# A change to a kernel

A Trainium2 kernel in raw Bass. Each change is traced through the code before it is run; then its result is given, and at the end why.

## The inputs

From the reference program:

~~~python
D_MODEL = 1024
BATCH = 1
SEQ = 1024
DEPTH = 1
D_MIX = D_MODEL
N_MIXERS = 4
GROUP_WIDTH = D_MIX // N_MIXERS
HEAD_DIM = 64
EPS = 1e-6
MASK_VALUE = -1e30
FOX_HEADS = GROUP_WIDTH // HEAD_DIM
FOX_BLOCK = 128
SSD_HEADS = GROUP_WIDTH // HEAD_DIM
SSD_GROUPS = 2
SSD_STATE = 64
SSD_CONV = 4
SSD_CHUNK = 128
SSD_CONV_DIM = GROUP_WIDTH + 2 * SSD_GROUPS * SSD_STATE
GLA_HEADS = 4
GLA_KEY_DIM = GROUP_WIDTH // 2
GLA_HEAD_K = GLA_KEY_DIM // GLA_HEADS
GLA_HEAD_V = GROUP_WIDTH // GLA_HEADS
GLA_GATE_RANK = 16
GLA_TAU = 16.0
GLA_CHUNK = 64
HGRN_HEADS = 4
HGRN_EXPAND = 64
HGRN_FDIM = HGRN_HEADS * HGRN_EXPAND
HGRN_HEAD_V = GROUP_WIDTH // HGRN_HEADS
HGRN_CHUNK = 16
N_MEM = 256
XA_HEADS = 4
XA_HEAD_DIM = D_MODEL // XA_HEADS
D_FF = 256 * ((8 * D_MODEL // 3 + 255) // 256)
FFN_CONV = 3
D_IN = sum(IN_SPLITS)
kernel_name = 'hybrid_fox_ssd_gla_hgrn2_block'
~~~

The reference program's inputs, by name, type and shape:

~~~text
x: float32 [1, 1024, 1024]
mem: float32 [1, 256, 1024]
ln_mix: float32 [1, 1024]
w_in: float32 [1, 1024, 3352]
w_out: float32 [1, 1024, 1024]
fox_f_bias: float32 [1, 4]
fox_qn: float32 [1, 64]
fox_kn: float32 [1, 64]
fox_on: float32 [1, 64]
ssd_conv_w: float32 [1, 4, 512]
ssd_conv_b: float32 [1, 512]
ssd_dt_bias: float32 [1, 4]
ssd_a_log: float32 [1, 4]
ssd_d: float32 [1, 4]
ssd_norm: float32 [1, 256]
gla_w_g2: float32 [1, 16, 128]
gla_b_g2: float32 [1, 128]
gla_norm: float32 [1, 64]
hgrn_lb_logits: float32 [1, 256]
hgrn_norm: float32 [1, 64]
ln_xattn: float32 [1, 1024]
mem_norm: float32 [1024]
xa_wq: float32 [1, 1024, 1024]
xa_wkv: float32 [1, 1024, 2048]
xa_wo: float32 [1, 1024, 1024]
xa_qn: float32 [1, 256]
xa_kn: float32 [1, 256]
ln_ffn: float32 [1, 1024]
ffn_w_up: float32 [1, 1024, 5632]
ffn_conv_w: float32 [1, 3, 2816]
ffn_conv_b: float32 [1, 2816]
ffn_w_down: float32 [1, 2816, 1024]
~~~

## The kernel

This version passes the check below. Parts that the changes do not touch are left out, as marked.

~~~python
from contextlib import ExitStack
import concourse.bass as bass
from concourse import mybir
F32 = mybir.dt.float32
F32R = mybir.dt.float32r
ACT = mybir.ActivationFunctionType
ALU = mybir.AluOpType
AX = mybir.AxisListType
P = 128
D = 1024
T = 1024
KT = D // P
NT = T // P
# ... lines 14 to 16 left out
N_MEM = 256
# ... lines 18 to 21 left out
class Phase:
# ... lines 23 to 29 left out
    def sem(self, s):
        one = self.sem_stack.enter_context(self.nc.semaphore(f"{self.name}_{s}"))
        self.sems.append(one)
        return one
    def early_sem(self, s):
        one = self.early_stack.enter_context(self.nc.semaphore(f"{self.name}_{s}"))
# ... lines 36 to 40 left out
    def sb(self, s, shape, dtype=F32):
        return self.stack.enter_context(self.nc.sbuf_tensor(f"{self.name}_{s}", shape, dtype))
    def ps(self, s, shape):
        return self.stack.enter_context(self.nc.psum_tensor(f"{self.name}_{s}", shape, F32))
# ... lines 45 to 86 left out
H0, F0, S0, G0 = 1, 9, 15, 21
PAD = 4
SW = PAD + T
SMALL, W1, A, B = 0, 1, 2, 8
MX0 = 16
SLOT_OF = [SMALL] + [B + j for j in range(8)] + [MX0 + j for j in range(6)] + [B + j for j in range(6)] + [A + j for j in range(6)]
DT_ROW, GA_ROW = 32, 64
CH_GLA, CH_HGRN = 64, 16
def spread(first, last, counts):
    out, m = [], first
    for c in counts:
        out.append((m, m + c))
# ... lines 99 to 110 stand in the diff
SSD_CONV, SSD_CHUNK = _SD[:4], _SD[4:]
KV_ITEMS = 4 * KT // 2
MEM_STATS, MEM_TR = NT - 3, NT - 2
def mixers_block(nc, cst, a, SL, MX, HH, HL, x, FCW, FCB):
    RAW, PART = 2, 2
    ident, eps, one = cst["ident"], cst["eps"], cst["one"]
    with Phase(nc, "mix") as ph:
        sem, sb = ph.sem, ph.sb
        WR = sb("wr", [P, RAW, KT, P])
        WH = sb("wh", [P, PART, KT, P], F32R)
        WL = sb("wl", [P, PART, KT, P], F32R)
        R10 = sb("scratch", [P, 2560])
        ST = sb("st", [P, NT, 3, 36])
# ... lines 124 to 136 stand in the diff
        CBS = sb("cbs", [P, 4])
        DSK = sb("dsk", [P, 2])
        WG2 = sb("wg2", [P, P])
        BG2 = sb("bg2", [P, 1])
        NM = sb("nm", [P, 32])
        SUM = sb("sum", [P, 32])
        RIN = sb("rin", [P, 32])
        BT = sb("bt", [P, P])
        INV = BT
# ... lines 146 to 152 stand in the diff
        data = lambda s: SL[:, s, PAD:SW] if s < MX0 else MX[:, s - MX0, :]
        tile = lambda s, i: data(s)[:, i * P:(i + 1) * P]
        w_loaded = [sem(f"w_loaded{i}") for i in range(RAW)]
        x_loaded = [ph.early_sem(f"x_loaded{i}") for i in range(NT)]
        made = {}
        used_before_gla = ("x_", "sm_", "hg_", "h_")
        def E(s):
            if s not in made:
                made[s] = ph.early_sem(s) if s.startswith(used_before_gla) else sem(s)
            return made[s]
        def own(eng, s):
            count = [0]
            def link(ins):
                count[0] += 1
                ins.then_inc(E(s), 1)
                eng.wait_ge(E(s), count[0])
            return link
        def two_rows(buf, slot):
            return buf[:, slot, :, :].rearrange("p a b -> p (a b)").rearrange("p (k c) -> p k c", k=2)
# ... lines 172 to 174 left out
        SC = [data(A + 2), data(A + 3), data(A + 4), data(B + 6)]
        CB = [data(A + 5), data(W1), data(MX0 + 4), data(MX0 + 5)]
        FQ, FK, FV = MX0, MX0 + 2, MX0 + 4
        PTS = [R10[:, NW * i:NW * (i + 1)] for i in range(4)]
        PAIRS = [(hp, i) for hp in range(2) for i in range(NT)]
        PIECES = [(u, c, hh) for u, (hp, i) in enumerate(PAIRS) for c in range(i // 4 + 1) for hh in range(2)]
        CUM = lambda hp: [("cum", 2 * hp + hh, h) for hh in range(2) for h in range(2)]
# ... lines 182 to 186 left out
        blocks = lambda i, g: range(4 * g, min(4 * g + 4, i + 1))
        scr = MX[:, 4:6, :].rearrange("p a b -> p (a b)")
        D_, SCD, EA = scr[:, 0:512], [scr[:, 512:1024], scr[:, 1024:1536]], scr[:, 1536:2048]
        CA, XDT, XDTE = data(W1)[:, 0:512], data(W1)[:, 512:768], data(W1)[:, 768:1024]
        CMC = [R10[:, 256 * i:256 * i + 256].rearrange("p (g t) -> p g t", g=2) for i in range(2)]
        QX = R10[:, 0:512].rearrange("p (h t) -> p h t", h=4)
        ATT = [R10[:, 512 + 512 * i:1024 + 512 * i].rearrange("p (h t) -> p h t", h=4) for i in range(2)]
# ... lines 194 to 202 stand in the diff
            for t, col in zip(places, w):
                UNITS.extend((half(data(t), h), col, ones, half(data(sq), h), half(data(rs), h)) for h in range(2))
        units((MX0 + 6, MX0 + 7), (6, 6), BO64, A + 4, A + 5)
        units((FQ, FQ + 1, FK, FK + 1), (0, 0, 1, 1), BO64, A + 2, A + 3)
        units((MX0, MX0 + 1), (2, 2), BO64, B + 6, B + 7)
        units((MX0 + 2, MX0 + 3), (3, 4), BO128, B + 6, B + 7)
        units((MX0 + 4, MX0 + 5), (5, 5), BO64, B + 6, B + 7)
        block = ph.inner.enter_context(nc.Block())
        @block.sync
        def _(sp):
            w = a["w_in"][0]
            narrow = ((0, OFF_FF, 4), (DT_ROW, OFF_DT, 4), (GA_ROW, OFF_GA, 16))
            def x_tile(i):
                sp.dma_start(MX[:, i, :], x[i * P:(i + 1) * P, :]).then_inc(x_loaded[i], 16)
# ... lines 217 to 256 left out
            for j in range(KV_ITEMS):
                n, (c, kk) = N_ITEMS + j, divmod(j, KT // 2)
                if j == 0:
                    sp.wait_ge(E("conv_out"), 4)
                    for t in range(2):
                        sp.dma_start(data(B + 6 + t), a["mem"][0, t * P:(t + 1) * P, :]).then_inc(E("mem_loaded"), 16)
# ... lines 263 to 267 left out
        def _(pool):
            link = own(pool, "pool_own")
            link(pool.memset(ident, 0.0))
            pool.affine_select(out=ident, in_=ident, compare_op=ALU.not_equal, fill=1.0, base=0,
# ... lines 272 to 277 left out
            link(pool.memset(PB[DT_ROW:64, 0:1], -1.0))
            pool.memset(WG2[:], 0.0).then_inc(E("zeroed"), 1)
            pool.memset(SL[:, :, 0:PAD], 0.0).then_inc(E("pads"), 1)
            pool.wait_ge(E("pads"), 1)
            pool.wait_ge(E("zeroed"), 1)
            pool.wait_ge(E("x_scaled"), 6)
# ... lines 284 to 291 stand in the diff
                link(pool.affine_select(out=m, in_=m, compare_op=cond, fill=fill, base=base, pattern=pattern,
# ... lines 293 to 328 stand in the diff
            for c in range(NT):
                if c >= 2:
                    pool.wait_ge(E("s_g"), c - 1)
                for g in range(2):
                    q = slice(64 * g, 64 * g + 64)
                    pool.tensor_copy(CMC[c % 2][q, g, :], tile(B + 5, c)[q, :]).then_inc(E("cmc"), 1)
                    pool.wait_ge(E("cmc"), 2 * c + g + 1)
            pool.wait_ge(E("mixed"), 3)
            pool.memset(R10[:, 512:1536], 0.0).then_inc(E("att_zero"), 1)
            pool.wait_ge(E("gla_q"), 1)
            for i in range(NT):
                if i >= 1:
                    pool.wait_ge(E("a_att"), i)
                pool.tensor_tensor(QX, tile(A, i).unsqueeze(1).to_broadcast([P, 4, P]),
                                   HM4[:].unsqueeze(2).to_broadcast([P, 4, P]), ALU.mult).then_inc(E("a_qx"), 1)
        @block.scalar
        def _(act):
            link = own(act, "act_own")
            act.preload_act_table_set(LN_EXP)
            def hi(n):
# ... lines 349 to 353 left out
                act.activation(WH[:, n % PART, :, :], WR[:, n % RAW, :, :], ACT.Copy).then_inc(E("g_hi"), 1)
            next_out = [0]
            def copy_out(upto):
                while next_out[0] < upto:
# ... lines 358 to 362 left out
                    act.activation(half(data(SLOT_OF[n]), h), gb[m % 2][:], ACT.Copy).then_inc(E("g_ev"), 1)
                    next_out[0] += 1
            def halves(m0, m1):
                for m in range(m0, m1):
                    copy_out(m)
                    if m % 2 == 0 and m >= 2:
                        hi(m // 2 + 1)
            def kv_out(c):
                for t in range(2):
                    act.wait_ge(E("g_mm"), 2 * (N_ITEMS + (c + 1) * KT // 2) - 1 + t)
                    act.activation(half(data(B + 2 * (c // 2) + t), c % 2), gb[t][:], ACT.Copy).then_inc(E("g_ev"), 1)
# ... lines 374 to 378 left out
            def memory_stats():
# ... lines 380 to 384 left out
                act.activation(MST[:, 2, :], MST[:, 1, :], ACT.Exp, scale=-0.5).then_inc(E("mem_rs"), 1)
# ... lines 386 to 395 left out
            def rstd(u):
# ... lines 397 to 400 left out
                act.activation(rs, M[4 + u % 2][:], ACT.Ln, bias=eps).then_inc(E("n_ln"), 1)
                act.wait_ge(E("n_ln"), u + 1)
                act.activation(rs, rs, ACT.Exp, scale=-0.5).then_inc(E("n_rs"), 1)
# ... lines 404 to 409 left out
            def x_stats(i):
# ... lines 411 to 416 left out
                act.activation(NST[:, 2, i:i + 1], NST[:, 1, i:i + 1], ACT.Exp, scale=-0.5).then_inc(E("x_rs"), 1)
# ... lines 418 to 430 left out
            halves(0, 3)
            copy_out(3)
            act.wait_ge(E("params"), 16 * N_PAR)
            act.activation(PB[DT_ROW:DT_ROW + 4, 2:3], PB[DT_ROW:DT_ROW + 4, 2:3], ACT.Exp).then_inc(E("sm_a"), 1)
            act.wait_ge(E("sm_abs"), 1)
            link(act.activation(MX[0:64, 6, :], MX[0:64, 4, :], ACT.Exp, scale=-1.0))
            act.activation(MX[0:64, 6, :], MX[0:64, 6, :], ACT.Ln, bias=one[0:64, :]).then_inc(E("sm_ln"), 1)
            act.wait_ge(E("sm_te"), 1)
            act.activation(MX[0:64, 4, :], MX[0:64, 4, :], ACT.Exp).then_inc(E("sm_we"), 1)
            def gate(k, z, th):
                act.activation(th, z, ACT.Tanh, scale=0.5).then_inc(E("gate_th"), 1)
            halves(3, 2 * F0)
            copy_out(2 * F0)
            for i in range(NT):
                act.wait_ge(E("st_tr"), i + 1)
                act.activation(ST[:, i, :, :], M3[i % 2][:, 0:3, 0:36], ACT.Copy).then_inc(E("st_ev"), 1)
# ... lines 447 to 479 stand in the diff
            for j in range(6):
                rstd(2 * j)
                rstd(2 * j + 1)
                if j < 5:
                    squares(2 * j + 2)
                    squares(2 * j + 3)
                halves(*begun(FOX_PRE[j]))
                for i in (2 * j, 2 * j + 1):
                    if i < NT:
                        act.wait_ge(E("vt_tr"), i + 1)
                        act.activation(VT[:, i, :], M[2 + i % 2][:, 0:256], ACT.Copy).then_inc(E("vt_ev"), 1)
            for p in range(2):
                gate(p, data(B + 6 + p), data(FV + p))
            def cum_out(entry):
# ... lines 494 to 498 left out
                act.activation(half(CB[h], v), M[3 + m % 2][:], ACT.Copy).then_inc(E("p_ev"), 1)
            def fox_exp(u):
                i = PAIRS[u][1]
                for hh in range(2):
                    n, sc = 2 * u + hh, SC[2 * (u % 2) + hh][:, 0:(i + 1) * P]
                    act.wait_ge(E("neg_max"), n + 1)
                    act.activation(sc, sc, ACT.Exp, bias=NM[:, n:n + 1], accum_out=SUM[:, n:n + 1]).then_inc(E("expd"), 1)
            def probs_out(u, g):
                i = PAIRS[u][1]
                w = len(blocks(i, g)) * P
                for hh in range(2):
# ... lines 510 to 513 left out
                    act.activation(PTS[2 * g + hh][:, 0:w], M[3 + m % 2][:, 0:w], ACT.Copy).then_inc(E("p_ev"), 1)
# ... lines 515 to 517 left out
            for u, (hp, i) in enumerate(PAIRS):
# ... lines 519 to 522 left out
                new = range(*begun((FOX_A[u][0], FOX_B[u][1])))
# ... lines 524 to 617 left out
        def _(dve):
            link = own(dve, "dve_own")
            def halves(m0, m1):
                for m in range(m0, m1):
                    if m % 2 == 0 and m >= 2:
                        lo(m // 2 + 1)
# ... lines 624 to 648 left out
            def x_lo(i):
                for g in range(2):
                    dve.wait_ge(E("x_hi"), 2 * i + g + 1)
                    part = (slice(None), slice(4 * g, 4 * g + 4), slice(i * P, (i + 1) * P))
                    dve.tensor_tensor(HL[part], M3[2 + (2 * i + g) % 4], HH[part], ALU.subtract).then_inc(E("x_lo"), 1)
# ... lines 654 to 671 left out
            link(dve.tensor_scalar(t1, x, PB[r, 0:1], PB[r, 1:2], ALU.mult, ALU.add))
# ... lines 673 to 675 left out
            link(dve.scalar_tensor_tensor(t1, t1, 0.0, e, ALU.min, ALU.subtract))
            link(dve.tensor_scalar(t2, t1, PB[r, 2:3], None, ALU.mult))
            dve.wait_ge(E("restart"), 1)
            link(dve.tensor_tensor_scan(x, MX[r, 5, :], t2, 0.0, ALU.mult, ALU.add))
            chunks = lambda v, ch: v.rearrange("p (c i) -> p c i", i=ch)
            ends = lambda v, ch: chunks(v, ch)[:, :, ch - 1:ch].to_broadcast([v.shape[0], T // ch, ch])
            dve.tensor_tensor(chunks(t2, P), ends(x, P), chunks(x, P), ALU.subtract).then_inc(E("sm_te"), 1)
            dve.wait_ge(E("sm_we"), 1)
            link(dve.scalar_tensor_tensor(t2, t1, -1.0, t2, ALU.mult, ALU.mult))
            dve.tensor_scalar(t1, t1, -1.0, None, ALU.mult).then_inc(E("sm_rows"), 1)
            halves(3, 2 * F0)
# ... lines 687 to 736 stand in the diff
            for p in range(2):
                gate(p, data(B + 6 + p), data(FV + p), mx(6 + p))
            dve.wait_ge(E("gated"), 2)
            dve.nop().then_inc(E("mixed"), 1)
            dve.wait_ge(E("st_ev"), NT)
            dve.wait_ge(E("masks"), 1)
            def logits(u):
                hp, i = PAIRS[u]
                keys, sc = (i + 1) * P, SC[2 * (u % 2):2 * (u % 2) + 2]
# ... lines 746 to 749 left out
                for c in range(i // 4 + 1):
                    for hh in range(2):
                        h, m, w = 2 * hp + hh, piece_of[(u, c, hh)], min(NW, keys - c * NW)
                        dve.wait_ge(E("sc_mm"), m + 1)
                        dve.scalar_tensor_tensor(sc[hh][:, c * NW:c * NW + w], M[m % 3][:, 0:w], ST[:, i, 0, h:h + 1],
                                                 CB[h][:, c * NW:c * NW + w], ALU.add, ALU.subtract)\
                           .then_inc(E("sc_read"), 1)
            def maxima(u):
                i = PAIRS[u][1]
                keys = (i + 1) * P
                for hh in range(2):
# ... lines 761 to 763 left out
                    dve.tensor_reduce(NM[:, n:n + 1], sc[:, 0:keys], AX.X, ALU.max, negate=True).then_inc(E("neg_max"), 1)
# ... lines 765 to 767 left out
            def fox_out(u):
                hp, i = PAIRS[u]
                dve.wait_ge(E("av_mm"), u + 1)
                dve.tensor_copy(INV[:], M[5][:, P:2 * P]).then_inc(E("inv"), 1)
                dve.wait_ge(E("inv"), u + 1)
                dve.tensor_tensor(MX[:, hp, i * P:(i + 1) * P], M[5][:, 0:P], INV[:], ALU.mult).then_inc(E("av_ev"), 1)
            logits(0)
            maxima(0)
            late = range(0)
            for u in range(len(PAIRS)):
# ... lines 778 to 786 left out
                late = range(*begun((FOX_A[u][0], FOX_B[u][1])))
# ... lines 788 to 927 left out
        def _(pe):
            def fill(s0, s1):
                for s in range(s0, s1):
                    m, k = divmod(s, KT)
                    n, h = half_at(m)
                    if k == 0 and h == 0:
                        pe.wait_ge(E("g_lo"), n + 1)
                    if k == 0 and m >= 2:
                        pe.wait_ge(E("g_ev"), m - 1)
                    mm = split_matmuls(pe, gb[m % 2][:], WH[:, n % PART, k, :], WL[:, n % PART, k, :],
                                       half(HH[:, k, :], h), half(HL[:, k, :], h), k == 0, k == KT - 1)
                    if k == KT - 1:
                        mm.then_inc(E("g_mm"), 1)
            def halves(m0, m1):
                fill(KT * m0, KT * m1)
            def kv(j0, j1):
                for j in range(j0, j1):
# ... lines 945 to 948 left out
                    for t in range(2):
                        tok = slice(t * P, (t + 1) * P)
                        for b in range(2):
                            k = 2 * kk + b
                            mm = split_matmuls(pe, gb[t][:], HH[:, k, tok], HL[:, k, tok], two_rows(WH, n % PART)[:, b, :],
                                               two_rows(WL, n % PART)[:, b, :], k == 0, k == KT - 1)
                        mm.then_inc(E("g_mm"), 1)
            def norms(u0, u1):
                for u in range(u0, u1):
# ... lines 958 to 961 left out
                    pe.matmul(M[4 + u % 2][:], ones[:], sq, start=True, stop=True).then_inc(E("n_ms"), 1)
            def row(r):
                return ident[:, r:r + 1].to_broadcast([P, P])
            def x_transposes(i):
                pe.wait_ge(E("x_scaled"), i + 1)
                for g in range(2):
# ... lines 968 to 970 left out
                    for k in range(4):
                        c = (4 * g + k) * P
                        last = pe.transpose(M3[2 + u % 4][:, k, :], XS[i % 2][:, c:c + P], ident)
                    last.then_inc(E("x_tr"), 1)
# ... lines 975 to 978 left out
            halves(0, 1)
            x_transposes(NT // 2 + 1)
            x_transposes(NT // 2 + 2)
            halves(1, 2)
            x_transposes(NT // 2 + 3)
            pe.wait_ge(E("x_lo"), 2 * NT)
            halves(2, 2 * F0)
            pe.wait_ge(E("sm_rows"), 1)
            for i in range(NT):
                if i >= 2:
                    pe.wait_ge(E("st_ev"), i - 1)
                tok = slice(i * P, (i + 1) * P)
                for j, v in enumerate((data(SMALL), data(W1), mx(4))):
# ... lines 992 to 1048 stand in the diff
                fill(*FOX_PRE[j])
                for i in (2 * j, 2 * j + 1):
                    if i >= NT:
                        continue
                    if i >= 2:
                        pe.wait_ge(E("vt_ev"), i - 1)
                    for v in range(2):
                        last = pe.transpose(M3[2 + i % 2][:, v, :], tile(FV + v, i), ident)
                    last.then_inc(E("vt_tr"), 1)
            def cum_row(entry):
# ... lines 1059 to 1062 left out
                pe.matmul(M[3 + m % 2][:], row(h), half(data(SMALL), v), start=True, stop=True).then_inc(E("p_tr"), 1)
# ... lines 1064 to 1072 left out
            def transposes(u, g):
                i = PAIRS[u][1]
                for hh in range(2):
# ... lines 1076 to 1078 left out
                    for k in blocks(i, g):
                        last = pe.transpose(M3[3 + m % 2][:, k % 4, :], SC[2 * (u % 2) + hh][:, k * P:(k + 1) * P], ident)
                    last.then_inc(E("p_tr"), 1)
            def outputs(u):
# ... lines 1083 to 1090 left out
                for g in range(i // 4 + 1):
                    pe.wait_ge(E("p_ev"), group_of[(u, g, 1)] + 1)
                    for k in blocks(i, g):
                        for hh in range(2):
                            mm = pe.matmul(M[5][64 * hh:64 * hh + 64, 0:P],
                                           VT[:, k, 128 * hp + 64 * hh:128 * hp + 64 * hh + 64],
                                           PTS[2 * g + hh][:, (k % 4) * P:(k % 4 + 1) * P], start=(k == 0), stop=(k == i),
                                           skip_group_check=True)
                mm.then_inc(E("av_mm"), 1)
# ... lines 1100 to 1103 left out
            for u, (hp, i) in enumerate(PAIRS):
                new = u + 1 < len(PAIRS)
# ... lines 1106 to 1126 left out
            def ssd_inputs(c):
                if c >= 1:
                    pe.wait_ge(E("s_x"), 3 * c)
                for j, s in enumerate((B + 2, B + 3, B + 4)):
                    last = pe.transpose(M3[0][:, j, :], tile(s, c), ident)
# ... lines 1132 to 1134 left out
                for h in range(4):
                    mm = pe.matmul(M3[2][:, h, :], row(DT_ROW + h), tile(SMALL, c), start=True, stop=True)
# ... lines 1137 to 1143 left out
            for c in range(NT):
                halves(*SSD_CHUNK[c])
                if c >= MEM_TR:
# ... lines 1147 to 1149 left out
                    for g in range(2):
                        if t == 1:
                            pe.wait_ge(E("mem_lo"), g + 1)
                        for k in range(4):
                            last = pe.transpose(gb[g][:, k * P:(k + 1) * P], tile(B + 6 + t, 4 * g + k), ident)
# ... lines 1155 to 1163 left out
                for h in range(4):
                    y = M3[3][64 * (h % 2):64 * (h % 2) + 64, h // 2, :]
                    pe.matmul(y, XDT[:, 64 * h:64 * h + 64], SCD[c % 2][:, P * h:P * h + P], start=True, stop=False,
                              skip_group_check=True)
                    mm = pe.matmul(y, S_SSD[:, h, :], CA[:, P * h:P * h + P], start=False, stop=True,
                                   skip_group_check=True)
# ... lines 1170 to 1183 left out
            def gla_scores(i):
                if i >= 1:
                    pe.wait_ge(E("a_vk"), i)
                for j in range(3):
                    last = pe.transpose(M3[0][:, j, :], tile((A + 2, A + 3, A + 1)[j], i), ident)
# ... lines 1189 to 1194 left out
            def gla_states(i):
# ... lines 1196 to 1198 left out
                vk = VK[i % 2]
                for c in range(2):
                    q = slice(64 * c, 64 * c + 64)
                    mm = pe.matmul(M[2 + c][:, 0:256], vk[q, 2, :], vk[q, 0:2, :].rearrange("p a b -> p (a b)"),
                                   start=True, stop=True)
                mm.then_inc(E("a_ds"), 1)
            def gla_outputs(i):
                vk = VK[i % 2]
# ... lines 1207 to 1210 left out
                yb = M3[4 + i % 2]
                for p in range(2):
# ... lines 1213 to 1215 left out
                    for c in range(2):
                        n = 2 * i + c
                        mm = pe.matmul(yb[:, p, 64 * c:64 * c + 64],
# ... lines 1219 to 1238 left out
def tail_block(nc, cst, a, x, out, XR, HH, HL, HALO, CW, CB, stored, SL, R0):
# ... lines 1240 to 1249 left out
    FRAW, FPART = 3, 3
    ident, eps = cst["ident"], cst["eps"]
    with Phase(nc, "tail") as ph:
# ... lines 1253 to 1265 left out
        XS = place("tail_xs", [P, 2, D], F32, offset=at)
        QT = place("tail_qt", [P, KT, P], F32, offset=at + 8 * kilo)
        LNB = place("tail_lnb", [P, D], F32, offset=at + 8 * kilo)
        PT = place("tail_pt", [P, 2, XA_HEADS, P], F32, offset=at + 12 * kilo)
        PR = place("tail_pr", [P, XA_HEADS, N_MEM], F32, offset=at + 16 * kilo)
# ... lines 1271 to 1286 left out
        FWH = [place(f"ff_wh{i}", [P, KT, P], F32R, offset=o) for i, o in
               enumerate((KEYS, KEYS + 8 * kilo, HIGH + 24 * kilo))]
        FWL = [place(f"ff_wl{i}", [P, KT, P], F32R, offset=o) for i, o in
# ... lines 1290 to 1316 left out
        WQ, WX, WF = 2 * KT, 4 * KT, 6 * KT
# ... lines 1318 to 1554 left out
        def _(dve):
# ... lines 1556 to 1558 left out
            def add(c, t):
# ... lines 1560 to 1760 left out
        def _(pe):
# ... lines 1762 to 1764 left out
            def transposes(i, g):
# ... lines 1766 to 1768 left out
                for k in range(4):
                    c = (4 * g + k) * P
                    last = pe.transpose(tr_bank(i, g)[:, k, :], XS[:, i % 2, c:c + P], ident)
                last.then_inc(transposed, 1)
            for k in range(KT):
                pe.wait_ge(src_lo, k + 1)
                pe.wait_ge(w_lo, k + 1)
                for t in range(NT):
                    mm = row(k, t, bank[t])
# ... lines 1778 to 1784 left out
            for h in range(2 * NT):
# ... lines 1786 to 1788 left out
                for k in range(4 * half, 4 * half + 4):
                    if t == 0:
                        pe.wait_ge(w_lo, KT + k + 1)
                    mm = row(KT + k, t, bank[t])
# ... lines 1793 to 1796 left out
            def query(t, c):
# ... lines 1798 to 1806 left out
                for k in range(KT):
                    mm = row(WQ + KT * c + k, t, bank[q_bank(t, c)])
                mm.then_inc(q_done, 1)
            def query_transposes(i):
# ... lines 1811 to 1813 left out
                for g in range(2):
                    if i == 0:
                        pe.wait_ge(k_ready, 4)
                    for j in range(4):
                        c = (4 * g + j) * P
                        last = pe.transpose(bank3[(2, 5)[g]][:, j, :], XS[:, i % 2, c:c + P], ident)
                    last.then_inc(q_tr, 1)
            def scores(i):
                pe.wait_ge(q_ready, 2 * i + 2)
                for g in range(2):
                    if i >= 1:
                        pe.wait_ge(expd, 4 * (i - 1) + 2 * g + 2)
                    for hh in range(2):
                        h = 2 * g + hh
                        for kk in range(2):
                            mm = pe.matmul(bank[3 + g][:, hh * N_MEM:(hh + 1) * N_MEM], QT[:, 2 * h + kk, :],
# ... lines 1830 to 1967 left out
def build(nc, a, out):
    x, mem = a["x"][0], a["mem"][0]
    with ExitStack() as ctx:
        sb = lambda c, s, shape, dt=F32: c.enter_context(nc.sbuf_tensor(s, shape, dt))
        ident, ones, eps = sb(ctx, "ident", [P, P]), sb(ctx, "ones1", [P, 1]), sb(ctx, "eps", [P, 1])
# ... lines 1973 to 1977 left out
        HH, HL = sb(ctx, "HH", [P, KT, T], F32R), sb(ctx, "HL", [P, KT, T], F32R)
# ... lines 1979 to 1999 left out
~~~

## The check

Each version is built for the chip and then run in the instruction-level simulator with its race detector on. The run must end, and the outputs must be finite and agree with the reference within bounds. A version can fail by a data race, a semaphore race, a deadlock, NaN or inf, wrong values, a read of memory that it has not written, or a refusal by the build. The simulator fills memory that was never written with NaN and refuses most reads of bytes that still belong to an earlier tile.

## Change 1, to the kernel above

~~~diff
--- before.py
+++ after.py
@@ -99,12 +99,12 @@
         m += c
     assert m == last
     return out
-_HG = spread(2 * F0, 2 * S0, [2, 2, 2, 2] + [1, 1, 1, 1, 0, 0, 0, 0])
-HG_PREP, HG_TILE = _HG[:4], _HG[4:]
 def in_two(spans):
     return spans[0::2], spans[1::2]
 def begun(span):
     return -(-span[0] // KT), -(-span[1] // KT)
+_HG = spread(2 * F0 * KT, 2 * S0 * KT, [16] * 4 + [2, 2] * NT)
+HG_PREP, (HG_A, HG_B) = _HG[:4], in_two(_HG[4:])
 _FX = spread(2 * S0 * KT, 2 * G0 * KT, [6, 6, 5, 5, 5, 5] + [2, 2] * 16)
 FOX_PRE, (FOX_A, FOX_B) = _FX[:6], in_two(_FX[6:])
 _SD = spread(2 * G0, 2 * N_ITEMS, [2, 2, 1, 1] + [1] * 6 + [0] * 2)
@@ -124,13 +124,12 @@
         NEGQ = sb("negq", [P, P])
         NEGK = sb("negk", [P, P])
         M64 = sb("m64", [P, P])
-        M16 = sb("m16", [P, P])
+        MC = sb("mc", [P, P])
         BM = sb("bm", [P, 4, 64])
         BO64 = sb("bo64", [P, P])
         BO128 = sb("bo128", [P, P])
         HM4 = sb("hm4", [P, 4])
         HM2 = sb("hm2", [P, 2])
-        CM8 = sb("cm8", [P, 8])
         PB = sb("pb", [P, 3])
         NWT = sb("nwt", [P, 8])
         CWS = sb("cws", [P, 4, 4])
@@ -146,7 +145,7 @@
         MST = sb("mst", [P, 3, 2])
         NST = sb("nst", [P, 3, NT])
         S_SSD = sb("s_ssd", [P, 4, 64])
-        ED = sb("ed", [P, 2, 64])
+        ED = sb("ed", [P, 2, 128])
         gb = [ph.ps(f"gb{i}", [P, NW]) for i in range(2)]
         M = [ph.ps(f"m{i}", [P, NW]) for i in range(6)]
         M3 = [m[:].rearrange("p (a b) -> p a b", b=P) for m in M]
@@ -194,9 +193,13 @@
         VK = [R10[:, 1536 + 512 * i:2048 + 512 * i].rearrange("p (a c) -> p a c", c=P) for i in range(2)]
         MEM_LN, MEM_SQ = R10[:, 512:1536], R10[:, 1536:2560]
         S_GLA = S_SSD[:].rearrange("p a b -> p (a b)")
-        work = SL[:, W1:W1 + 5, :].rearrange("p a b -> p (a b)")
-        VX = work[:, 0:2048].rearrange("p (h c d) -> p h c d", h=4, c=8)
-        S_HG = work[:, 2048:2048 + 2304].rearrange("p (q c e) -> p q c e", q=2, c=9)
+        work = SL[:, A:A + 4, :].rearrange("p a b -> p (a b)")
+        KLO = [[work[:, 768 * (2 * b + p):768 * (2 * b + p) + 256] for p in range(2)] for b in range(2)]
+        KHI = [[work[:, 768 * (2 * b + p) + 256:768 * (2 * b + p) + 768] for p in range(2)] for b in range(2)]
+        S_HG = [work[:, 3072 + 256 * b:3328 + 256 * b].rearrange("p (q e) -> p q e", q=2) for b in range(2)]
+        QE = [work[:, 3584 + 256 * b:3840 + 256 * b].rearrange("p (q t) -> p q t", q=2) for b in range(2)]
+        DECAY = [data(W1)[:, 512 * p:512 * p + 512] for p in range(2)]
+        EC, EX = [ED[:, p, 0:64] for p in range(2)], [ED[:, p, 64:128] for p in range(2)]
         XS, XSQ, LNX = (data(A), data(A + 1)), data(A + 2), data(A + 3)
         UNITS = []
         def units(places, w, ones, sq, rs):
@@ -284,8 +287,8 @@
             link(pool.memset(MX[0:64, 5, :], 1.0))
             pool.memset(MX[DT_ROW:64, 5, 0:T:P], 0.0).then_inc(E("restart"), 1)
             pool.wait_ge(E("restart"), 1)
-            for m, v in ((NEGQ, 0.0), (NEGK, 0.0), (M64, 1.0), (M16, 1.0), (BM, 1.0), (BO64, 1.0 / 64), (HM4, 1.0),
-                         (HM2, 1.0), (CM8, 1.0)):
+            for m, v in ((NEGQ, 0.0), (NEGK, 0.0), (M64, 1.0), (MC, 1.0), (BM, 1.0), (BO64, 1.0 / 64), (HM4, 1.0),
+                         (HM2, 1.0)):
                 link(pool.memset(m[:], v))
             link(pool.memset(BO128[:], 1.0 / P))
             def keep(m, cond, base, pattern, mult, fill=0.0):
@@ -293,36 +296,35 @@
                                         channel_multiplier=mult))
             keep(NEGQ[:], ALU.is_ge, 0, [[-1, P]], 1, NEG)
             keep(NEGK[:], ALU.is_ge, 0, [[1, P]], -1, NEG)
-            for m, ch in ((M64, CH_GLA), (M16, CH_HGRN)):
-                v = m[:].rearrange("p (c i) -> p c i", i=ch)
-                keep(m[:], ALU.is_ge, 0, [[1, P]], -1)
-                keep(v, ALU.is_ge, 0, [[-ch, P // ch], [0, ch]], 1)
+            keep(MC[:], ALU.is_ge, 0, [[1, P]], -1)
+            keep(M64[:], ALU.is_ge, 0, [[1, P]], -1)
+            keep(M64[:].rearrange("p (c i) -> p c i", i=CH_GLA), ALU.is_ge, 0, [[-CH_GLA, P // CH_GLA], [0, CH_GLA]], 1)
             for m, n in ((BM, 4), (BO64, 2)):
                 w = P // n
                 v = m[:] if m is BM else m[:].rearrange("p (h d) -> p h d", h=n)
                 keep(v, ALU.is_ge, 0, [[-w, n], [0, 64]], 1)
                 keep(v, ALU.is_ge, w - 1, [[w, n], [0, 64]], -1)
-            for m, n in ((HM4, 4), (HM2, 2), (CM8, 8)):
+            for m, n in ((HM4, 4), (HM2, 2)):
                 w = P // n
                 keep(m[:], ALU.is_ge, 0, [[-w, n]], 1)
                 keep(m[:], ALU.is_ge, w - 1, [[w, n]], -1)
             pool.memset(S_SSD[:], 0.0).then_inc(E("masks"), 1)
             pool.memset(R10[:, 512:1536], 0.0).then_inc(E("att_zero"), 1)
             pool.wait_ge(E("h_prep"), 2)
-            pool.memset(work[:, 2048:2048 + 2304], 0.0).then_inc(E("s_zero"), 1)
+            pool.memset(work[:, 3072:3584], 0.0).then_inc(E("s_zero"), 1)
             for i in range(NT):
                 if i >= 1:
                     pool.wait_ge(E("h_att"), i)
                 for p in range(2):
                     pool.tensor_tensor(QX[:, 2 * p:2 * p + 2, :], tile(B + p, i).unsqueeze(1).to_broadcast([P, 2, P]),
                                        HM2[:].unsqueeze(2).to_broadcast([P, 2, P]), ALU.mult).then_inc(E("h_qx"), 1)
-                pool.wait_ge(E("h_vk"), i + 1)
-                for h in range(4):
-                    if i >= 1:
-                        pool.wait_ge(E("h_ds"), 4 * (i - 1) + h + 1)
-                    v = VK[i % 2][:, h // 2, 64 * (h % 2):64 * (h % 2) + 64]
-                    pool.tensor_tensor(VX[:, h, :, :], v.unsqueeze(1).to_broadcast([P, 8, 64]),
-                                       CM8[:].unsqueeze(2).to_broadcast([P, 8, 64]), ALU.mult).then_inc(E("h_vx"), 1)
+                if i >= 2:
+                    pool.wait_ge(E("h_y"), i - 1)
+                for p in range(2):
+                    pool.tensor_tensor(QE[i % 2][:, p, :].rearrange("p (c j) -> p c j", j=CH_HGRN),
+                                       tile(B + p, i).rearrange("p (c j) -> p c j", j=CH_HGRN),
+                                       EX[p][:, 8 * i:8 * i + 8].unsqueeze(2).to_broadcast([P, 8, CH_HGRN]), ALU.mult)\
+                        .then_inc(E("h_qe"), 1)
             pool.wait_ge(E("mixed"), 2)
             link(pool.memset(R10[:, 0:512], 0.0))
             pool.wait_ge(E("conv_out"), 4)
@@ -447,33 +449,37 @@
             a0, a1, a2 = data(A), data(A + 1), data(A + 2)
             act.preload_act_table_set(LN_EXP)
             for p in range(2):
-                halves(*HG_PREP[2 * p])
+                halves(*begun(HG_PREP[2 * p]))
                 act.wait_ge(E("hg_abs"), p + 1)
                 link(act.activation(a0, a0, ACT.Exp, scale=-1.0))
                 act.activation(a0, a0, ACT.Ln, bias=one).then_inc(E("hg_ln"), 1)
                 act.wait_ge(E("hg_cum"), p + 1)
                 act.activation(data(B + 2 + p), data(B + 2 + p), ACT.Exp).then_inc(E("hg_k"), 1)
                 act.activation(a0, a2, ACT.Exp).then_inc(E("hg_e1"), 1)
-                halves(*HG_PREP[2 * p + 1])
+                act.wait_ge(E("hg_ends"), p + 1)
+                act.activation(ED[:, p, :], a1[:, 64:192], ACT.Exp).then_inc(E("hg_ed"), 1)
+                act.activation(DECAY[p], DECAY[p], ACT.Exp).then_inc(E("hg_ed"), 1)
+                halves(*begun(HG_PREP[2 * p + 1]))
                 act.wait_ge(E("hg_q"), p + 1)
                 act.activation(a0, a2, ACT.Exp, scale=-1.0).then_inc(E("hg_e2"), 1)
                 act.wait_ge(E("hg_te"), p + 1)
                 act.activation(a2, a2, ACT.Exp).then_inc(E("hg_e3"), 1)
-            for i in range(NT):
+            def hgrn_vk(i):
                 act.wait_ge(E("h_tr"), i + 1)
                 if i >= 2:
-                    act.wait_ge(E("h_y"), 2 * (i - 1))
+                    act.wait_ge(E("h_y"), i - 1)
                 act.activation(VK[i % 2], M3[0], ACT.Copy).then_inc(E("h_vk"), 1)
-                if i >= 1:
-                    halves(*HG_TILE[i - 1])
-                    act.wait_ge(E("h_y"), 2 * i)
-                    act.activation(MX[:, 6:8, (i - 1) * P:i * P], M3[0][:, 0:2, :], ACT.Copy)\
-                       .then_inc(E("h_yev"), 1)
-            halves(*HG_TILE[NT - 1])
-            act.wait_ge(E("h_y"), 2 * NT)
-            link(act.activation(MX[:, 6:8, (NT - 1) * P:], M3[0][:, 0:2, :], ACT.Copy))
+            hgrn_vk(0)
+            for i in range(NT):
+                if i + 1 < NT:
+                    hgrn_vk(i + 1)
+                new = range(*begun((HG_A[i][0], HG_B[i][1])))
+                act.wait_ge(E("h_y"), i + 1)
+                act.activation(MX[:, 6:8, i * P:(i + 1) * P], M3[4][:, 0:2, :], ACT.Copy).then_inc(E("h_yev"), 1)
+                for m in new:
+                    halves(m, m + 1)
+            act.wait_ge(E("h_yev"), NT)
             copy_out(2 * S0)
-            act.wait_ge(E("h_s"), 32 * NT)
             act.preload_act_table_set(LN_EXP)
             squares(0)
             squares(1)
@@ -687,50 +693,88 @@
             a0, a1, a2, a3 = (data(A + j) for j in range(4))
             link(dve.memset(a3, 1.0))
             link(dve.memset(SL[:, A + 3, PAD:SW:CH_HGRN], 0.0))
+            ends16 = lambda j: SL[:, A + j, PAD + CH_HGRN - 1:SW:CH_HGRN]
+            low, cum, before = a1[:, 0:64], a1[:, 64:128], a1[:, 128:192]
+            dve.wait_ge(E("st_tr"), NT)
             for p in range(2):
                 z, q, kin = data(B + 2 + p), data(B + p), data(A + 4 + p)
                 dve.wait_ge(E("g_ev"), 2 * F0)
                 dve.scalar_tensor_tensor(a0, z, -1.0, z, ALU.mult, ALU.max).then_inc(E("hg_abs"), 1)
-                halves(*HG_PREP[2 * p])
+                halves(*begun(HG_PREP[2 * p]))
                 dve.wait_ge(E("hg_ln"), p + 1)
+                if p:
+                    dve.wait_ge(E("hg_ed"), 2 * p)
                 link(dve.scalar_tensor_tensor(a1, z, 0.0, a0, ALU.min, ALU.subtract))
                 link(dve.tensor_tensor(z, a1, z, ALU.subtract))
                 dve.tensor_tensor_scan(a2, a3, a1, 0.0, ALU.mult, ALU.add).then_inc(E("hg_cum"), 1)
+                dve.wait_ge(E("hg_cum"), p + 1)
+                link(dve.tensor_copy(low, ends16(2)))
+                link(dve.tensor_tensor_scan(cum, SL[:, A + 3, PAD:PAD + 128:2], low, 0.0, ALU.mult, ALU.add))
+                by_tile = cum.rearrange("p (t c) -> p t c", c=8)
+                dve.tensor_tensor(before, cum, low, ALU.subtract).then_inc(E("hg_dif"), 1)
+                dve.tensor_tensor(DECAY[p].rearrange("p (t a b) -> p t a b", a=8, b=8),
+                                  by_tile.unsqueeze(3).to_broadcast([P, NT, 8, 8]),
+                                  by_tile.unsqueeze(2).to_broadcast([P, NT, 8, 8]), ALU.subtract).then_inc(E("hg_dif"), 1)
+                dve.wait_ge(E("hg_dif"), 2 * p + 2)
+                dve.nop().then_inc(E("hg_ends"), 1)
                 dve.wait_ge(E("hg_e1"), p + 1)
-                link(dve.tensor_copy(ED[:, p, :], SL[:, A, PAD + CH_HGRN - 1:SW:CH_HGRN]))
                 dve.tensor_tensor(q, q, a0, ALU.mult).then_inc(E("hg_q"), 1)
-                halves(*HG_PREP[2 * p + 1])
+                halves(*begun(HG_PREP[2 * p + 1]))
                 dve.wait_ge(E("hg_e2"), p + 1)
                 link(dve.tensor_tensor(kin, z, a0, ALU.mult))
-                link(dve.tensor_copy(a1[:, 0:64], SL[:, A + 2, PAD + CH_HGRN - 1:SW:CH_HGRN]))
-                dve.tensor_tensor(chunks(a2, CH_HGRN), a1[:, 0:64].unsqueeze(2).to_broadcast([P, 64, CH_HGRN]),
+                dve.tensor_tensor(chunks(a2, CH_HGRN), low.unsqueeze(2).to_broadcast([P, 64, CH_HGRN]),
                                   chunks(a2, CH_HGRN), ALU.subtract).then_inc(E("hg_te"), 1)
                 dve.wait_ge(E("hg_e3"), p + 1)
                 dve.tensor_tensor(z, z, a2, ALU.mult).then_inc(E("h_prep"), 1)
-            dve.wait_ge(E("att_zero"), 1)
-            dve.wait_ge(E("s_zero"), 1)
-            for i in range(NT):
+            dve.wait_ge(E("h_prep"), 2)
+            dve.wait_ge(E("hg_ed"), 4)
+            def hgrn_keys(i):
+                if i >= 2:
+                    dve.wait_ge(E("h_att"), i - 1)
+                    dve.wait_ge(E("h_tr"), i - 1)
+                for p in range(2):
+                    k = tile(B + 2 + p, i).rearrange("p (b j) -> p b j", j=CH_HGRN)
+                    decay = DECAY[p][:, 64 * i:64 * i + 64].rearrange("p (a b) -> p a b", b=8)
+                    for buf, a, nb in ((KLO[i % 2][p], 0, 4), (KHI[i % 2][p], 4, 8)):
+                        dve.tensor_tensor(buf.rearrange("p (a b j) -> p a b j", a=4, b=nb),
+                                          k[:, 0:nb, :].unsqueeze(1).to_broadcast([P, 4, nb, CH_HGRN]),
+                                          decay[:, a:a + 4, 0:nb].unsqueeze(3).to_broadcast([P, 4, nb, CH_HGRN]),
+                                          ALU.mult).then_inc(E("h_ka"), 1)
+            def hgrn_mask(i):
                 dve.wait_ge(E("h_att"), i + 1)
                 if i >= 2:
-                    dve.wait_ge(E("h_y"), 2 * (i - 1))
-                dve.copy_predicated(ATT[i % 2], M16[:].bitcast(mybir.dt.uint32).unsqueeze(1).to_broadcast([P, 4, P]),
-                                    M3[1]).then_inc(E("h_am"), 1)
-                halves(*HG_TILE[i])
+                    dve.wait_ge(E("h_y"), i - 1)
+                dve.copy_predicated(ATT[i % 2], MC[:].bitcast(mybir.dt.uint32).unsqueeze(1).to_broadcast([P, 4, P]),
+                                    M3[1 + 4 * (i % 2)]).then_inc(E("h_am"), 1)
+            def hgrn_update(i):
+                dve.wait_ge(E("h_ds"), i + 1)
+                if i >= 1:
+                    dve.wait_ge(E("h_s"), 4 * i)
+                    dve.wait_ge(E("h_y"), i)
                 for p in range(2):
-                    dve.wait_ge(E("h_ds"), 4 * i + 2 * p + 2)
-                    if i >= 1:
-                        dve.wait_ge(E("h_y"), 2 * (i - 1) + p + 1)
-                    for c in range(8):
-                        n = 8 * i + c
-                        for hh in range(2):
-                            q = slice(64 * hh, 64 * hh + 64)
-                            m = 16 * (2 * i + p) + 2 * c + hh
-                            if n >= 1 and c >= 1:
-                                dve.wait_ge(E("h_s"), m - 1)
-                            dve.scalar_tensor_tensor(S_HG[q, p, (n + 1) % 9, 64 * hh:64 * hh + 64],
-                                                     S_HG[q, p, n % 9, 64 * hh:64 * hh + 64], ED[q, p, n:n + 1],
-                                                     M[2 + 2 * p + hh][q, 64 * c:64 * c + 64], ALU.mult, ALU.add)\
-                               .then_inc(E("h_s"), 1)
+                    for hh in range(2):
+                        q, e = slice(64 * hh, 64 * hh + 64), slice(64 * hh, 64 * hh + 64)
+                        dve.scalar_tensor_tensor(S_HG[(i + 1) % 2][q, p, e], S_HG[i % 2][q, p, e],
+                                                 EC[p][q, 8 * i + 7:8 * i + 8], M3[2 + i % 2][q, p, e], ALU.mult, ALU.add)\
+                           .then_inc(E("h_s"), 1)
+            hgrn_keys(0)
+            hgrn_keys(1)
+            dve.wait_ge(E("att_zero"), 1)
+            hgrn_mask(0)
+            dve.wait_ge(E("s_zero"), 1)
+            late = range(0)
+            for i in range(NT):
+                if i + 1 < NT:
+                    hgrn_update(i)
+                if i + 2 < NT:
+                    hgrn_keys(i + 2)
+                if i + 1 < NT:
+                    hgrn_mask(i + 1)
+                for m in late:
+                    halves(m, m + 1)
+                late = range(*begun((HG_A[i][0], HG_B[i][1])))
+            for m in late:
+                halves(m, m + 1)
             for j in range(6):
                 norms(2 * j, 2 * j + 2)
                 halves(*begun(FOX_PRE[j]))
@@ -992,57 +1036,65 @@
                     last = pe.transpose(M3[i % 2][:, j, 0:64], v[0:64, tok], ident[0:64, 0:64])
                 last.then_inc(E("st_tr"), 1)
             for j in range(4):
-                halves(*HG_PREP[j])
+                fill(*HG_PREP[j])
             pe.wait_ge(E("h_prep"), 2)
-            def hgrn_scores(i):
+            def hgrn_transposes(i):
                 if i >= 1:
                     pe.wait_ge(E("h_vk"), i)
+                for j in range(2):
+                    pe.transpose(M3[0][:, j, :], tile(B + 4 + j, i), ident)
+                pe.wait_ge(E("h_ka"), 4 * i + 4)
+                for j in range(2):
+                    last = pe.transpose(M3[0][:, 2 + j, :], KHI[i % 2][j][:, 3 * P:4 * P], ident)
+                last.then_inc(E("h_tr"), 1)
+            def hgrn_scores(i):
+                pe.wait_ge(E("h_qx"), 2 * i + 2)
                 if i >= 2:
-                    pe.wait_ge(E("h_yev"), i - 1)
-                for j in range(4):
-                    last = pe.transpose(M3[0][:, j, :], tile((B + 4, B + 5, B + 2, B + 3)[j], i), ident)
-                last.then_inc(E("h_tr"), 1)
-                pe.wait_ge(E("h_qx"), 2 * i + 2)
+                    pe.wait_ge(E("h_am"), i - 1)
+                att = M3[1 + 4 * (i % 2)]
+                for p in range(2):
+                    pe.matmul(att[:, 2 * p:2 * p + 2, :], tile(A + 4 + p, i), QX[:, 2 * p:2 * p + 2, :], start=True, stop=True,
+                              skip_group_check=True)
+                    for a in range(1, 8):
+                        keys, q = KLO[i % 2][p][:, 64 * (a - 1):64 * (a - 1) + 16 * a] if a <= 4 else \
+                            KHI[i % 2][p][:, P * (a - 5):P * (a - 5) + 16 * a], slice(16 * a, 16 * a + 16)
+                        mm = pe.matmul(att[0:16 * a, 2 * p:2 * p + 2, q], keys, QX[:, 2 * p:2 * p + 2, q], start=True,
+                                       stop=True, skip_group_check=True)
+                mm.then_inc(E("h_att"), 1)
+            def hgrn_states(i):
+                pe.wait_ge(E("h_vk"), i + 1)
+                if i >= 2:
+                    pe.wait_ge(E("h_s"), 4 * (i - 1))
+                for p in range(2):
+                    mm = pe.matmul(M3[2 + i % 2][:, p, :], VK[i % 2][:, 2 + p, :], VK[i % 2][:, p, :], start=True, stop=True)
+                mm.then_inc(E("h_ds"), 1)
+            def hgrn_outputs(i):
+                vk, yb = VK[i % 2], M3[4]
+                pe.wait_ge(E("h_vk"), i + 1)
+                pe.wait_ge(E("h_am"), i + 1)
+                pe.wait_ge(E("h_qe"), 2 * i + 2)
+                pe.wait_ge(E("s_zero"), 1)
                 if i >= 1:
-                    pe.wait_ge(E("h_am"), i)
+                    pe.wait_ge(E("h_s"), 4 * i)
+                    pe.wait_ge(E("h_yev"), i)
                 for p in range(2):
-                    mm = pe.matmul(M[1][:, 256 * p:256 * p + 256], tile(A + 4 + p, i),
-                                   QX[:, 2 * p:2 * p + 2, :].rearrange("p h t -> p (h t)"), start=True, stop=True)
-                mm.then_inc(E("h_att"), 1)
-            def hgrn_states(i, p):
-                for h in (2 * p, 2 * p + 1):
-                    pe.wait_ge(E("h_vx"), 4 * i + h + 1)
-                    if i >= 1:
-                        pe.wait_ge(E("h_s"), 16 * (2 * (i - 1) + p + 1))
-                    pe.matmul(M[2 + h][:], VK[i % 2][:, 2 + p, :], VX[:, h, :, :].rearrange("p c d -> p (c d)"),
-                              start=True, stop=True).then_inc(E("h_ds"), 1)
-            def hgrn_outputs(i, p):
-                vk = VK[i % 2]
-                pe.wait_ge(E("h_am"), i + 1)
-                pe.wait_ge(E("h_s"), 32 * i + 16 * p + 16)
-                pe.wait_ge(E("h_vk"), min(i + 2, NT))
-                if i >= 1:
-                    pe.wait_ge(E("h_yev"), i)
-                yb = M3[0]
-                for hh in range(2):
-                    pe.matmul(yb[64 * hh:64 * hh + 64, p, :], vk[:, p, 64 * hh:64 * hh + 64], ATT[i % 2][:, 2 * p + hh, :],
-                              start=True, stop=False, skip_group_check=True)
-                for c in range(8):
-                    mm = pe.matmul(yb[:, p, 16 * c:16 * c + 16], S_HG[:, p, (8 * i + c) % 9, :],
-                                   tile(B + p, i)[:, 16 * c:16 * c + 16], start=False, stop=True,
+                    for hh in range(2):
+                        pe.matmul(yb[64 * hh:64 * hh + 64, p, :], vk[:, p, 64 * hh:64 * hh + 64], ATT[i % 2][:, 2 * p + hh, :],
+                                  start=True, stop=False, skip_group_check=True)
+                    mm = pe.matmul(yb[:, p, :], S_HG[i % 2][:, p, :], QE[i % 2][:, p, :], start=False, stop=True,
                                    skip_group_check=True)
                 mm.then_inc(E("h_y"), 1)
+            hgrn_transposes(0)
             hgrn_scores(0)
-            for p in range(2):
-                hgrn_states(0, p)
             for i in range(NT):
                 if i + 1 < NT:
+                    hgrn_transposes(i + 1)
+                    hgrn_states(i)
+                fill(*HG_A[i])
+                hgrn_outputs(i)
+                if i + 1 < NT:
                     hgrn_scores(i + 1)
-                halves(*HG_TILE[i])
-                for p in range(2):
-                    hgrn_outputs(i, p)
-                    if i + 1 < NT:
-                        hgrn_states(i + 1, p)
+                fill(*HG_B[i])
             pe.wait_ge(E("g_ev"), 2 * S0)
             for j in range(6):
                 norms(2 * j, 2 * j + 2)
~~~

### Trace

**Step 1. Hunks in order.**
- Spans: `_HG` is counted in matmul steps, split into `HG_PREP`, `HG_A` and `HG_B`.
- Tiles: `M16` becomes `MC`, `CM8` goes, and `ED` doubles to [P,2,128].
- Views: `work` moves to slots A..A+3 and holds `KLO`, `KHI`, `S_HG`, `QE`. `DECAY` sits in slot W1; `EC` and `EX` sit in `ED`.
- Pool: masks, a zeroing of 3072:3584, and `QE` with `h_qe` in place of `VX`.
- ACT: `hg_ed` exponentials, `hgrn_vk`, y evacuated from bank M[4], and the final `h_s` wait removed.
- DVE: `low`, `cum`, `before`, `DECAY`, then keys, masks and one state update per tile.
- PE: transposes into M[0], scores in M[1]/M[5], states in M[2]/M[3], y in M[4].

**Step 2. Spans.** `_HG` runs from 144 to 240: 4·16 + 16·2 = 96, so `assert m == last` holds. The prep spans round to halves 18–20, 20–22, 22–24 and 24–26, as before. With A and B joined, the tiles give half 26 at i=0, 27 at i=2, 28 at i=4, 29 at i=6, and none at odd i. `in_two` and `begun` now precede their use.

**Step 3. Space.** `ED` adds 512 B and `CM8` returns 32 B, a growth of 480 B. The total cannot be formed because allocations are hidden. The last `work` index is 3584+512 = 4096, below 4·1028 = 4112. Keys end at 3072, where `S_HG` begins. `tile(A + 4 + p)` is slots 6 and 7, outside `work`.

**Step 4. Preparation on DVE and ACT.** `low` takes the 64 chunk ends after `dve.wait_ge(E("hg_cum"), p + 1)`. The second scan's multiplier, `PAD:PAD + 128:2`, samples offsets 0,2,…,126. Its zeros lie at multiples of 16, so it restarts every 8 entries, once per tile. `before` and `DECAY` each raise `hg_dif`; the wait for 2p+2 (2, then 4) precedes the nop that raises `hg_ends`. ACT waits for that before reading `a1[:, 64:192]` and `DECAY[p]`.

Can p=1 overwrite `a1` too early? `dve.wait_ge(E("hg_ed"), 2 * p)` stands before the write. Can `DECAY` overwrite W1 while PE transposes it? `dve.wait_ge(E("st_tr"), NT)` closes that, and PE reaches those transposes without needing later DVE work.

**Step 5. Pool reading `EX`.** Pool waits only for `h_prep` ≥ 2, not `hg_ed`. Is the ED write ordered? The DVE `h_prep` follows `hg_e3`, issued on ACT after both `hg_ed` activations. The Trainium skill states that the ScalarE queue is strict FIFO, which carries the order to Pool.

**Step 6. Overlaying a0..a3.** `hgrn_keys(0)` and `hgrn_keys(1)` write over a0–a2 after `h_prep` 2 and `hg_ed` 4, so ACT's reads and DVE's own reads of those slots are done. Pool's zeroing and `QE` touch the end of a2 and a3 after `h_prep` 2; both scans reading a3 were awaited earlier.

**Step 7. Overflow.** Does `DECAY` hold only decays? Its entry is cum[a]−cum[b], positive for b>a. At a=0, b=7 it sums 112 log-sigmoids with the sign turned, perhaps 80–90, so Exp can give inf. Who reads it? `KLO` reads rows 0–3 with b in 0–3; `KHI` reads rows 4–7 with b in 0–7. Either way b−a is at most 3, or 48 tokens, roughly e^39 at similar gates, which is finite. The rows 0–3, b 4–7 block has no reader. Only a check on the written intermediate itself could object; the outputs cannot receive it.

**Step 8. Scores.** For a=1, the keys are KLO columns 0:16, row 0. For a=4, they are 192:256, row 3. For a=5, KHI 0:80 is row 4; for a=7, 256:368 is row 6. Each uses decay row a−1 and blocks b≤a−1, so the inflated b>a parts are skipped. `z` already decays to its chunk end, so the product reaches the end of block a−1, and q adds the decay inside block a.

The full matmul supplies the diagonal; narrow ones with `start=True` overwrite columns 16a:16a+16 on rows 0:16a. `MC` keeps query ≥ key. The skill says that `first_mm` clears bits but not data and that matmuls complete in program order, so earlier columns survive and overwrites land last.

**Step 9. States and outputs.** KHI row 7 gives the keys at tile end, and `VK[2+p]`ᵀ·`VK[p]` gives key by value. `EC` at 8i+7 is the whole-tile decay. Only diagonal head blocks of the zeroed `S_HG` are updated. For y, two `start=True` writes cover partitions 0–63 and 64–127, then the state term adds on the same columns. The p=1 clear comes after p=0 is complete.

**Step 10. First trips.** T0 waits for `h_ka` 4 and gives `h_tr` 1. S0 waits for `h_qx` 2 and gives `h_att` 1. At i=0, T1 needs `h_ka` 8 (`hgrn_keys(1)`, no wait) and `h_vk` 1. States give `h_ds` 1; outputs need `h_am` 1 and `h_qe` 2. S1 then gives `h_att` 2, which frees `hgrn_mask(1)`. DVE's first trip needs `h_ds` 1 for the update and `h_att` 1, `h_tr` 1 for keys(2). T2's `h_ka` 12 follows.

**Step 11. Middle and last trips.** At i=3, states write M[3] after `h_s` 8 (update 1 done). Update 3 writes `S_HG[0]` after `h_y` 3, so output 2 has read it. VK, ATT and QE reuse all wait for `h_y` i−1. Output 3 needs `h_yev` 3, raised by ACT after tile 2. At i=7, `h_s` is 28 from seven updates and `h_am` is 8; states(7) is skipped on both sides.

**Step 12. Projection interleave.** Half 28 starts at i=4, needing `g_ev` 27 and `g_lo` 15. ACT's half 27 at i=2 copies half 26, finished at PE i=1. `lo(14)` runs on DVE trip 1, after work PE completes in trip 1. Half 29 at i=6 needs `g_ev` 28, given at ACT i=4. No cycle appears. The bodies of `lo` and `hi` are left out.

**Step 13. Removed wait.** ACT no longer waits for `h_s` 256. Could squares overwrite live data? ACT has passed `h_y` 8, whose producer waited for `h_s` 28, `h_qe` 16 and `h_am` 8. PE's norm banks M[4]/M[5] are free after `g_ev` 30, raised after `act.wait_ge(E("h_yev"), NT)`, and `h_am` 8.

**Step 14. Operands.** Pool touches only SBUF. The update reads PSUM through one input. Key multiplies use three free dimensions, fitting the "three 3-D patterns" of the instruction.

**Step 15. Forecast.** No failing path was found. The riskiest new access is `DECAY` with its positive exponents, contained by slice `decay[:, a:a + 4, 0:nb]`; a residual risk is a finiteness check on every instruction's result. A pass is expected.

Verdict before the run: it passes the check (chance of passing: 66 in 100).

### Result

The version produced NaN or inf.

~~~text
NonfiniteError: dt.float32@slots_set+1032:[[16448, 128], [1, 512]]_acted has 647 nonfinite elements, 0.98724365234375%
~~~

## Trying a fix

Step 7 found this: offset 1032 is 1028 + `PAD`, the start of `data(W1)`, so the 512 columns are `DECAY[0]` after Exp, and the 647 bad elements fit its unread b>a corner. A repair must cap exponents at zero before ACT; `DECAY[1]` needs it too.

~~~diff
--- before.py
+++ after.py
@@ -717,4 +717,5 @@
                                   by_tile.unsqueeze(2).to_broadcast([P, NT, 8, 8]), ALU.subtract).then_inc(E("hg_dif"), 1)
                 dve.wait_ge(E("hg_dif"), 2 * p + 2)
+                link(dve.tensor_scalar(DECAY[p], DECAY[p], 0.0, None, ALU.min))
                 dve.nop().then_inc(E("hg_ends"), 1)
                 dve.wait_ge(E("hg_e1"), p + 1)
~~~

Every entry the matmuls use has b at most a, so its exponent is at most zero and `ALU.min` leaves it alone; the others become one after Exp. `link` waits for the clamp before the nop raises `hg_ends`, so ACT reads capped values. No space or semaphore is added. The remaining risk is a later fault hidden by the early stop, such as Pool reading `EX` on `h_prep` alone, or a bound missed by the new scores. Chance of passing: 81 in 100.

The patched version passed the check.

The run confirms that capping `DECAY` before Exp is enough for the check; the patched version was not run on a chip. The patch cures the overflow at its source: entries with b ≤ a keep their values, and both values of p pass through the new line. It gives up no part of the change and costs one more awaited DVE instruction per p. The same run executed Pool's read of `EX` with the race detector on, and no race was reported. By the printed code the outputs are the same with or without the clamp: it removes the inf that the check rejects, not a wrong output.

## Why change 1 failed

The check lists NaN or inf as a failure of its own, and the result shows it applied to what this activation writes, read or not. Before the change, each positive exponent in this part spanned at most one chunk of `CH_HGRN` = 16 tokens.

The code indicates that only the checker objects: the matmuls use only columns with b ≤ a. No chip run is shown.

The trace in hindsight. Step 7 had the cause in hand and closed it on the wrong question. It showed that the b=4–7 block of rows 0–3 has no reader, which is correct, but the check does not ask for a reader: an infinite result of an activation fails by itself.

The write of `DECAY[p]`, followed only by the wait for `hg_dif` and `dve.nop().then_inc(E("hg_ends"), 1)` before the Exp, showed that nothing bounded the exponent.

Step 15 repeated the slip: it said "No failing path was found" while naming a check on every result as a residual risk. It also called the positive exponents contained by `decay[:, a:a + 4, 0:nb]`, but that slice limits only what the key multiplies read, not what the Exp writes. The values depend on the inputs, so a certain overflow could not be claimed, but it deserved to lead the forecast.

To carry over. When a change exponentiates a full matrix of differences of a cumulative log gate, bound the unused triangle too, or do not compute it: under a check that rejects inf on the way, an overflowing entry fails even with no reader.
